# A change to a kernel

A Trainium2 kernel in raw Bass. Each change is traced through the code before it is run; then its result is given, and at the end why.

## The inputs

From the reference program:

~~~python
D_MODEL = 1024
BATCH = 1
SEQ = 1024
DEPTH = 1
D_MIX = D_MODEL
D_A = D_MIX // 2
D_B = D_MIX - D_A
CHUNK = 128
H_A = 4
HD_A = D_A // H_A
H_B = 4
HD_B = D_B // H_B
CONV_W = 31
D_FF = 4 * D_MODEL
IN_COLS = 2 * D_A + 2 * D_B
EPS = 1e-6
DEPTH_2 = 2
N_A_LAYERS = DEPTH_2 // 2
N_B_LAYERS = DEPTH_2 - N_A_LAYERS
QB = 128
DA_HEAD_DIM = 64
DA_HEADS = D_MODEL // (2 * DA_HEAD_DIM)
DA_QK = DA_HEADS * 2 * DA_HEAD_DIM
DA_V = DA_HEADS * 2 * DA_HEAD_DIM
DA_IN = 2 * DA_QK + DA_V + DA_V
LAMBDA_INIT = tuple(0.8 - 0.6 * math.exp(-0.3 * l) for l in range(N_A_LAYERS))
SB_HEAD_DIM = 64
SB_HEADS = D_MODEL // SB_HEAD_DIM
SB_W = SB_HEADS * SB_HEAD_DIM
SB_IN = SB_W + SB_W
ROPE_THETA = 500000.0
ROT_DIM = DA_HEAD_DIM // 4
RMS_EPS = 1e-6
_drawn_inputs = setup_inputs
def setup_inputs(seed=0):
    out = dict(first_inputs(seed))
    for name, value in second_inputs(seed + 1).items():
        if name != "x":
            out[name + "_2"] = value
    return out
def setup_inputs(seed=0):
    import zlib
    import numpy as np
    out = dict(_drawn_inputs(seed))
    spreads = {}
    factors = {'sgu_ln_g': 3.856,
     'sgu_ln_b': 8.0,
     'conv_ln_b': 4.939,
     'a_norm_2': 4.021,
     'a_q_norm_2': 8.0,
     'a_k_norm_2': 8.0,
     'a_lq1_2': 7.542,
     'a_lk1_2': 5.4,
     'a_lk2_2': 4.772,
     'a_subln_2': 6.245,
     'kv_norm_2': 7.005,
     'b_norm_2': 7.102}
    for name, (base, spread) in spreads.items():
        noise = np.random.default_rng([zlib.crc32(name.encode()), seed]).standard_normal(out[name].shape)
        drawn = base * np.exp(spread * noise) if base else spread * noise
        out[name] = __import__('jax').numpy.asarray(drawn.astype(out[name].dtype))
    for name, factor in factors.items():
        out[name] = (out[name] * factor).astype(out[name].dtype)
    return out
~~~

## The kernel

This version passes the check below. Parts that the changes do not touch are left out, as marked.

~~~python
import math
from contextlib import ExitStack
import concourse.bass as bass
from concourse import mybir
F32 = mybir.dt.float32
F16 = mybir.dt.float16
BF16 = mybir.dt.bfloat16
I32 = mybir.dt.int32
ALU = mybir.AluOpType
ACT = mybir.ActivationFunctionType
AX = mybir.AxisListType
P = 128
S = 1024
D = 1024
NT = S // P
# ... lines 16 to 31 left out
    def up(self, *key, by=1):
        self.n += by
        self.value[key] = self.n
        return self.sem, by
    def at(self, *key):
        return self.sem, self.value.get(key, 1)
    def last(self):
        return self.sem, self.n
class Nothing:
    def then_inc(self, sem, by):
        return self
# ... lines 43 to 45 left out
    def wait_ge(self, sem, value):
        if sem and self.passed.get(sem.name, 0) < value:
            self.passed[sem.name] = value
            if self.engine:
                self.engine.wait_ge(sem, value)
    def matmul(self, *a, **k):
        return self.engine.matmul(*a, **k) if self.engine else Nothing()
    def transpose(self, *a):
        return self.engine.transpose(*a) if self.engine else Nothing()
    def dma_start(self, *a):
        return self.engine.dma_start(*a) if self.engine else Nothing()
    def activation(self, *a, **k):
        return self.engine.activation(*a, **k) if self.engine else Nothing()
    def copy(self, *a):
        return self.engine.copy(*a) if self.engine else Nothing()
    def memset(self, *a):
        return self.engine.memset(*a) if self.engine else Nothing()
    def tensor_copy(self, *a):
        return self.engine.tensor_copy(*a) if self.engine else Nothing()
    def tensor_tensor(self, *a):
        return self.engine.tensor_tensor(*a) if self.engine else Nothing()
    def tensor_scalar(self, *a):
        return self.engine.tensor_scalar(*a) if self.engine else Nothing()
    def scalar_tensor_tensor(self, out, in0, scalar, in1, op0, op1):
        if not self.engine:
            return Nothing()
        return self.engine.scalar_tensor_tensor(out=out, in0=in0, scalar=scalar, in1=in1, op0=op0, op1=op1)
    def tensor_tensor_reduce(self, *a):
        return self.engine.tensor_tensor_reduce(*a) if self.engine else Nothing()
    def tensor_tensor_scan(self, *a):
        return self.engine.tensor_tensor_scan(*a) if self.engine else Nothing()
    def tensor_reduce(self, *a, **k):
        return self.engine.tensor_reduce(*a, **k) if self.engine else Nothing()
# ... lines 79 to 89 left out
        self.turn, self.place, self.held, self.before, self.emptied = 0, {}, {}, {}, {}
    def again(self):
        self.turn, self.held = 0, {}
    def take(self, key, among=range(8)):
        i = among[self.turn % len(among)]
        self.turn += 1
        return self.take_at(key, i)
    def take_at(self, key, i):
        self.place[key], self.before[key] = i, self.held.get(i)
        self.held[i] = key
        return self.aps[i]
    def ap(self, key):
        return self.aps[self.place.get(key, 0)]
    def empty(self, keys, signal, *mark):
        up = signal.up(*mark)
        for key in keys:
            self.emptied[key] = signal.last()
        return up
    def free(self, key):
        return self.emptied.get(self.before[key], (None, 0))
# ... lines 110 to 130 left out
def block_kernel(nc, A):
    ctx = ExitStack()
    with ctx:
        def sb(name, shape, dt=F32):
            return ctx.enter_context(nc.sbuf_tensor(name, shape, dt))
        signals = {}
        def sig(name):
            if name not in signals:
                signals[name] = Signal(ctx.enter_context(nc.semaphore("s_" + name)))
            return signals[name]
        R0 = sb("R0", [P, 8192])
        R1 = sb("R1", [P, 8192])
        R2 = sb("R2", [P, 8192])
        R3 = sb("R3", [P, 4096 + 4 * (S + PAD)])
        RG = sb("RG", [P, 16384])
        WS = RG[:, 8192:16384]
        ident = sb("ident", [P, P])
        ones = sb("ones", [P, P])
        OV = sb("OV", [P, 2304])
# ... lines 150 to 159 left out
        identb = sb("identb", [P, P], BF16)
        maskb = sb("maskb", [P, P], BF16)
# ... lines 162 to 175 left out
        PS = ctx.enter_context(nc.psum_tensor("PS", [P, 4096], F32))
        banks = Banks(PS)
        xs = nc.dram_tensor("xspill", [P, 8192], F32, kind="Internal").ap()
        xs2 = nc.dram_tensor("xspill2", [P, 8192], F32, kind="Internal").ap()
        HINV = scl[:, 0:6]
        ssc, osc, wsc, ainv = scl[:, 14:15], scl[:, 15:17], lamt[:, 6:8], scl[:, 17:18]
        ksc, zsc, nsc, vsc = (scl[:, 6 + 2 * i:8 + 2 * i] for i in range(4))
        def col(i, n=1):
            return scl[:, i:i + n]
        def w_col(i, j):
            return col(72 + 3 * (i % 4) + j)
        def w_inv(i):
            return col(48 + i % 3)
        def w_scale(i, j=0):
            return col(51 + 2 * (i % 3) + j)
# ... lines 191 to 207 left out
        def view_kt(R):
            return R[:, 0:8192].rearrange("p (k n) -> p k n", k=8)
# ... lines 210 to 224 left out
        def cols512(n):
            return slice(512 * n, 512 * n + 512)
# ... lines 227 to 239 left out
        V = R3[:, 0:4096].rearrange("p (t d) -> p t d", t=8)
# ... lines 241 to 251 left out
        SQF = [SQ2n, SQ1]
        QT = R2[:, :].bitcast(F16).rearrange("p (t s k q) -> p t s k q", t=8, s=2, k=8)
        KTt = R3[:, 0:8192].bitcast(F16).rearrange("p (s k n) -> p s k n", s=2, k=8)
        VV = R1[:, :].bitcast(F16).rearrange("p (s t d) -> p s t d", s=2, t=8)
        GG = R0[:, :].rearrange("p (t d) -> p t d", t=8)
        EA = [WS[:, 1024 * i:1024 * i + 1024] for i in range(3)]
        E2 = [WS[:, 3072 + 1024 * i:4096 + 1024 * i] for i in range(4)]
        AD = [a.bitcast(F16).rearrange("p (s n) -> p s n", s=2) for a in E2]
        AT = [a.bitcast(F16).rearrange("p (s j q) -> p s j q", s=2, j=8) for a in (OV[:, 0:1024], WS[:, 7168:8192])]
# ... lines 261 to 273 stand in the diff
        tile_first = [(mi, n) for mi in range(4) for n in range(2)]
# ... lines 275 to 281 stand in the diff
            return [("down", c, mi, n) for mi in range(8)]
        ff_middle = {c: down_order(c - 2, 0) + down_order(c - 2, 1) for c in range(2, 8)}
        ff_end = [down_order(6, 0), down_order(7, 0), down_order(6, 1) + down_order(7, 1)]
        def tensor(e):
            full = sig("bank_full")
            def product_t(i, m, n, rhs, key):
                b = banks.take(key)
                e.wait_ge(*sig("weight").at(i))
                e.wait_ge(*banks.free(key))
                last = 3 if w_wide(i) else 7
                for k in range(last + 1):
                    for ws, hs in ((0, 0), (0, 1), (1, 0)):
                        mm = e.matmul(b, w_half(i, ws)[:, k, 128 * m:128 * m + 128], rhs(k, n, hs),
                                      start=(k == 0 and ws + hs == 0), stop=(k == last and ws == 1))
                mm.then_inc(*full.up(*key))
                last_product[i] = key
            def product_n(i, t, key):
                b = banks.take(key)
                e.wait_ge(*sig("weight").at(i))
                e.wait_ge(*banks.free(key))
                for k in range(8):
                    for hs, ws in ((0, 0), (0, 1), (1, 0)):
                        mm = e.matmul(b, h_lhs(k, t, hs), w_half(i, ws)[:, k, :],
                                      start=(k == 0 and ws + hs == 0), stop=(k == 7 and hs == 1))
                mm.then_inc(*full.up(*key))
# ... lines 307 to 310 left out
            def sums(name, n, sq):
                b = banks.take(("sums", name, n))
                e.wait_ge(*sig("squares").at(name, n))
                e.wait_ge(*banks.free(("sums", name, n)))
                for t in range(4):
                    for k in range(2):
                        mm = e.matmul(b[:, t:t + 1], sq[:, k, 128 * t:128 * t + 128], ones[:, 0:1],
                                      start=(k == 0), stop=(k == 1))
                mm.then_inc(*full.up("sums", name, n))
            def spread(*key):
                b = banks.take(("spread",) + key)
                e.wait_ge(*sig("diagonal").at(*key))
                e.wait_ge(*banks.free(("spread",) + key))
                e.matmul(b, ones[:, :], dg[:, :, :].rearrange("p t q -> p (t q)"),
                         start=True, stop=True).then_inc(*full.up("spread", *key))
            for n in range(2):
                for k in range(8):
# ... lines 328 to 332 left out
                    for t in range(4):
                        mm = e.transpose(b[:, 128 * t:128 * t + 128], X0[:, 4 * n + t, 128 * k:128 * k + 128],
# ... lines 335 to 417 left out
            def up(c):
                for z, (mi, n) in enumerate(half_first):
                    if c == 0 and z == 1:
                        sums("norm2", 1, SQ2n)
                    if c == 0 and z == 3:
                        spread("norm2", 1)
                    wait_h("norm2", n)
                    product_t(UP[c], mi, n, h_rhs, ("up", c, mi, n))
# ... lines 426 to 511 left out
            for u in range(N + 4):
                if u < N:
                    i, h = da_units[u]
                    w = width(i)
                    for c in range(2):
# ... lines 517 to 524 left out
                        e.matmul(z[:, n - 128:n], identb[:, :], maskb[:, :], start=False, stop=True,
                                 skip_group_check=True).then_inc(*full.up("za", u, c))
                if u >= 4:
                    i, h = da_units[u - 4]
                    g, at = h // 4, AT[(u - 4) % 2]
                    if h % 4 == 0:
                        bo = banks.take_at(("pva", i, g), 6 + g)
                        e.wait_ge(*banks.free(("pva", i, g)))
                        e.wait_ge(*sig("bank_dve").at("vv", 1, NT - 1))
                    bo = banks.ap(("pva", i, g))
# ... lines 535 to 537 left out
                    for j in range(i + 1):
                        for a, b in ((0, 0), (0, 1), (1, 0)):
                            mm = e.matmul(bo[:, 128 * (h % 4):128 * (h % 4) + 128], at[:, a, j, :],
                                          VV[:, b, j, 128 * h:128 * h + 128],
                                          start=(j + a + b == 0), stop=(j == i and a == 1))
                    mm.then_inc(*full.up("pva", i, h))
# ... lines 544 to 558 left out
            for c in range(2):
                for z, (mi, n) in enumerate(half_first if c == 0 else tile_first):
# ... lines 561 to 564 left out
                    wait_h("kv_norm_2", n)
# ... lines 566 to 571 left out
            for c in range(2):
                for z, (mi, n) in enumerate(half_first if c == 0 else tile_first):
                    if c == 0 and z == 0:
                        spread("b_norm_2", 1)
                    wait_h("b_norm_2", n)
                    product_t(36 + c, mi, n, h_rhs, ("q2", c, mi, n))
# ... lines 578 to 587 stand in the diff
                        mm = e.transpose(b[:, 128 * k:128 * k + 128], GG[:, i, at:at + 128], ident[:, :])
# ... lines 589 to 635 stand in the diff
                    for k in range(4):
                        mm = e.transpose(b[:, 128 * k:128 * k + 128], XB3[:, 4 * c + k, 128 * t:128 * t + 128],
                                         ident[:, :])
                    mm.then_inc(*full.up("xr", t, c))
        def vector(e):
            full, step = sig("bank_full"), sig("dve_step")
            def measure(i):
                e.wait_ge(*sig("raw1" if i == 1 else "raw").at(i))
                e.tensor_reduce(w_col(i, 0), w_raw(i), AX.X, ALU.max,
                                apply_absolute_value=True).then_inc(*sig("w_peak").up(i))
            def power(inv, f, top, bits=14):
                e.tensor_scalar(inv, top, TINY, 2.0 ** -bits, ALU.max, ALU.mult).then_inc(*step.up())
                e.wait_ge(*step.last())
                e.tensor_scalar(inv.bitcast(I32), inv.bitcast(I32), EXPONENT, None,
                                ALU.bitwise_and).then_inc(*step.up())
                e.wait_ge(*step.last())
                return e.reciprocal(f, inv)
            def low_half(high, low, src, f):
                return e.scalar_tensor_tensor(low, src, f, high, ALU.mult, ALU.subtract)
            def convert(i):
                e.wait_ge(*sig("w_top").at(i))
                power(w_inv(i), w_col(i, 2), w_col(i, 1)).then_inc(*sig("w_factor").up(i))
                e.wait_ge(*sig("w_high").at(i))
                s = w_slot(i)
                low_half(s[:, 0:4096], s[:, 4096:8192], w_raw(i), w_col(i, 2)).then_inc(*sig("weight").up(i))
# ... lines 661 to 665 left out
            def scale(i, inv, j=0):
                e.wait_ge(*sig("weight").at(i))
                e.tensor_tensor(w_scale(i, j), w_inv(i), inv, ALU.mult).then_inc(*sig("w_scale").up(i, j))
            def h_scale(i, norm):
                at = NORM[norm]
                scale(i, HINV[:, at:at + 1])
# ... lines 672 to 717 left out
            def bank_low(key, dst):
                e.wait_ge(*sig("bank_high").at(*key))
                e.scalar_tensor_tensor(dst, banks.ap(key), 2.0 ** -20, bank_high(key), ALU.mult,
                                       ALU.subtract).then_inc(*banks.empty([key], sig("bank_dve"), *key))
# ... lines 722 to 732 left out
            e.tensor_copy(maskb[:, :], mq_t).then_inc(*sig("constants").up("mask_q"))
# ... lines 734 to 757 left out
            e.tensor_copy(bsK, line_t[:, 1536:2048]).then_inc(*sig("constants").up("sgu_b"))
# ... lines 759 to 761 left out
            e.tensor_scalar(subln, LB0[:, 384:512], 1.0 - LAM0, None, ALU.mult).then_inc(*sig("constants").up("subln"))
# ... lines 763 to 787 left out
            e.tensor_tensor(ssc, scl[:, 6:7], scl[:, 7:8], ALU.mult).then_inc(*sig("constants").up("ssc"))
# ... lines 789 to 1004 left out
            e.tensor_copy(identh, ident[:, :]).then_inc(*sig("constants").up("identh"))
# ... lines 1006 to 1055 left out
            def turned_pair(name, i, u, dst16, out):
                b = banks.ap((name, u, 0)).bitcast(F16).rearrange("p (s j q) -> p s j q", s=2, j=4)[:, :, 0:i + 1, :]
                e.wait_ge(*full.at(name, u, 1))
                e.tensor_copy(dst16[:, :, 0:i + 1, :], b).then_inc(*banks.empty([(name, u, 0)], out, u))
            def turned_half(name, i, u, s, dst16, out):
                b = banks.ap((name, u, s)).bitcast(F16).rearrange("p (j q) -> p j q", j=8)[:, 0:i + 1, :]
                e.wait_ge(*full.at(name, u, s))
                e.tensor_copy(dst16[:, s, 0:i + 1, :], b).then_inc(*banks.empty([(name, u, s)], out, *((u,) if s else (u, 0))))
# ... lines 1064 to 1163 left out
            for c in range(2):
# ... lines 1165 to 1174 left out
                e.tensor_scalar(ksc[:, c:c + 1], w_inv(32 + c), HINV[:, 4:5], 2.0 ** 37, ALU.mult,
                                ALU.mult).then_inc(*sig("ksc").up(c))
            def b_h(n, before):
                diagonal(before, ("b_norm_2", n), 4 * n)
                normalize("b_norm_2", n, X3, lambda k: OV[:, 512 * (k % 4):512 * (k % 4) + 512])
# ... lines 1180 to 1189 stand in the diff
                for z, (mi, n) in enumerate(half_first if c == 0 else tile_first):
                    if c == 0 and z == 0:
                        b_h(1, ("b_norm_2", 0))
                    feed(36 + c, z + 1)
                    bank_low(("q2", c, mi, n), Q2[:, 1, 4 * c + mi, cols512(n)])
# ... lines 1195 to 1199 left out
                e.tensor_scalar(nsc[:, c:c + 1], zsc[:, c:c + 1], -1.0, None, ALU.mult).then_inc(*sig("zsc").up(c))
            h_scale(38, "b_norm_2")
            h_scale(39, "b_norm_2")
            measure(40)
            convert(40)
# ... lines 1205 to 1277 stand in the diff
                e.wait_ge(*sig("w_factor").at(i))
                j = {40: 39, 41: 37, 31: 28}.get(i, i - 3)
                if j >= 0:
                    e.wait_ge(*full.at(*last_product.get(j, ())))
                if i == 31:
                    e.wait_ge(*full.at("pva", NT - 1, 7))
                    e.wait_ge(*sig("joined_a").at(63))
# ... lines 1285 to 1290 stand in the diff
                    convert(CONVERT[i, use])
            def squares(name, n, X, sq, *ready):
                for r in ready:
                    e.wait_ge(*r)
                e.activation(sq[:, 0:4, :], X[:, 0:4, cols512(n)], ACT.Square).then_inc(*sig("squares_act").up(name, n))
                e.wait_ge(*full.at("sums", name, n))
                e.wait_ge(*sig("constants").at("eps"))
                e.activation(st[:, 4 * n:4 * n + 4], banks.ap(("sums", name, n))[:, 0:4], ACT.Sqrt, bias=epst[:, 0:1],
                             scale=1.0 / D).then_inc(*banks.empty([("sums", name, n)], sig("root"), name, n))
            def normalize(name, n, sq, *ready):
                for r in ready:
                    e.wait_ge(*r)
                for k in range(8):
                    e.wait_ge(*sig("h_raw").at(name, n, k))
                    e.copy(HT[:, 4 * n:4 * n + 4, 0, k, :], tokens4(sq(k))).then_inc(*sig("h_high").up(name, n, k))
            def bank_high_act(key):
                e.wait_ge(*full.at(*key))
                e.activation(bank_high(key), banks.ap(key), ACT.Copy, scale=2.0 ** -20).then_inc(
                    *sig("bank_high").up(*key))
            e.dma_start(ident[:, :], A["c_ident"]).then_inc(*sig("ident_in").up(by=16))
# ... lines 1311 to 1327 left out
            for n in range(2):
                for k in range(0, 8, 2):
                    e.wait_ge(*full.at("xt", n, k))
                    e.copy(XT[:, k, cols512(n)], banks.ap(("xt", n, k))).then_inc(
# ... lines 1332 to 1339 left out
            def scaled_taps(k):
                for m, w in taps_act[:k]:
# ... lines 1342 to 1347 left out
                    e.activation(R2[:, 2048 + 1024 * j:3072 + 1024 * j], G[:, m, w:w + S], ACT.Copy,
                                 scale=taps[:, 4 * w + m:4 * w + m + 1]).then_inc(*sig("tap").up(m, w))
# ... lines 1350 to 1443 left out
            def up(c):
                for z in range(8):
                    if c == 0 and z == 1:
                        squares("norm2", 1, XT, SQ2n, sig("bank_dve").at("out", 1, 3, 1), sig("mix_low").at(1, 6))
                    if c == 0 and z == 3:
                        normalize("norm2", 1, lambda k: SQ2n[:, k, :])
                    feed(UP[c], z + 1)
                    for y in range(z + 1) if c == 0 and z == 3 else [z] if c or z > 3 else []:
                        ff_relu(c, y)
# ... lines 1453 to 1562 left out
            for u in range(N + 4):
# ... lines 1564 to 1582 left out
                if u >= 4 and da_units[u - 4][1] % 4 == 3:
                    i, h = da_units[u - 4]
                    g = h // 4
                    bo = banks.ap(("pva", i, g))
# ... lines 1587 to 1591 left out
                    e.activation(OO[:, 1024 * i + 512 * g:1024 * i + 512 * g + 512], bo, ACT.Copy,
                                 scale=osc[:, g:g + 1]).then_inc(*banks.empty([("pva", i, g)], sig("o_out"), i, g))
                if 3 <= u < N + 3:
                    v = u - 3
                    i = da_units[v][0]
                    if i >= 4 or v % 2 == 0:
                        if v >= 2:
                            e.wait_ge(*full.at("pva", *da_units[v - 2]))
                        if i >= 4:
                            b = banks.ap(("ta", v, 0)).bitcast(F16).rearrange("p (j q) -> p j q", j=8)[:, 0:i + 1, :]
                            e.wait_ge(*full.at("ta", v, 0))
                            e.copy(AT[v % 2][:, 0, 0:i + 1, :], b).then_inc(
                                *banks.empty([("ta", v, 0)], sig("turned_a_act"), v))
                        else:
                            b = banks.ap(("ta", v, 0)).bitcast(F16).rearrange("p (s j q) -> p s j q", s=2, j=4)
                            e.wait_ge(*full.at("ta", v, 1))
                            e.copy(AT[v % 2][:, :, 0:i + 1, :], b[:, :, 0:i + 1, :]).then_inc(
# ... lines 1609 to 1635 left out
            for t in range(NT):
                for c in range(2):
                    feed(34 + c, t + 1)
# ... lines 1639 to 1645 stand in the diff
                for z, (mi, n) in enumerate(half_first if c == 0 else tile_first):
                    if c == 0 and z == 0:
                        normalize("b_norm_2", 1, lambda k: OV[:, 512 * (k % 4):512 * (k % 4) + 512], full.at("v2", 1, 7))
# ... lines 1649 to 1654 left out
            e.dma_start(OV[:, 2048:2176], A["c_ms"]).then_inc(*sig("mask_in").up(by=16))
            for t in range(NT):
                for c in range(2):
                    key = ("g2", t, c)
                    e.wait_ge(*full.at("g2", t, 1))
                    e.wait_ge(*sig("w_scale").at(38 + c, 0))
                    e.activation(GG[:, t, cols512(c)], banks.ap(key), ACT.Silu, scale=w_scale(38 + c)).then_inc(
                        *banks.empty([key], sig("bank_act"), *key))
            convert(40)
            def gate_high(i):
# ... lines 1665 to 1717 stand in the diff
            def measure(i):
                e.wait_ge(*sig("w_peak").at(i))
                across(w_col(i, 1), w_col(i, 0)).then_inc(*sig("w_top").up(i))
# ... lines 1721 to 1723 left out
            def normalize(name, n, sq):
                for k in range(1, 8, 2):
                    e.wait_ge(*sig("h_high").at(name, n, k))
                    e.tensor_tensor(HT[:, 4 * n:4 * n + 4, 1, k, :], tokens4(sq(k)), HT[:, 4 * n:4 * n + 4, 0, k, :],
                                    ALU.subtract).then_inc(*sig("h_low_pool").up(name, n, k))
            e.wait_ge(*sig("gain_peak").at())
            across(scl[:, 12:18], scl[:, 6:12]).then_inc(*sig("gain_top").up())
# ... lines 1731 to 1775 left out
            def up(c):
                for z in range(8):
                    if c == 0 and z == 3:
                        normalize("norm2", 1, lambda k: SQ2n[:, k, :])
                    feed(UP[c], z + 1)
                e.wait_ge(*sig("ff_peak").at(c))
                across(col(121 + c % 2), col(112 + c % 2)).then_inc(*sig("ff_top").up(c))
# ... lines 1783 to 1821 left out
            for t in range(NT):
                if t == NT - 1:
                    measure(30)
                gg = GG[:, t, :].rearrange("p (h e) -> p h e", h=8)
# ... lines 1826 to 1828 left out
            def finish_tile(i):
# ... lines 1830 to 1837 left out
                e.tensor_tensor(o, o, GG[:, i, :], ALU.mult).then_inc(*sig("o_gated_pool").up(i))
            def finish_peak(bt4):
                e.wait_ge(*sig("o_peak").at(bt4))
                across(col(124), col(123)).then_inc(*sig("o_top").up(bt4))
            N = len(da_units)
            for u in range(N + 4):
                if 2 <= u < N + 2:
# ... lines 1845 to 1847 left out
                    e.tensor_tensor(AD[v % 4][:, 1, 0:w], EA[v % 3][:, 0:w], AD[v % 4][:, 0, 0:w],
                                    ALU.subtract).then_inc(*sig("split_a").up(v))
# ... lines 1850 to 1866 left out
            for t in range(NT):
                for c in range(2):
                    feed(34 + c, t + 1)
                if t == 4:
                    normalize("b_norm_2", 0, lambda k: OV[:, 512 * (k % 4):512 * (k % 4) + 512])
            normalize("b_norm_2", 1, lambda k: OV[:, 512 * (k % 4):512 * (k % 4) + 512])
            for c in range(2):
# ... lines 1874 to 1891 stand in the diff
                name = "raw1" if i == 1 else "raw"
                if i > 1:
                    e.wait_ge(*sig("weight").at(0 if i == 2 else i - 1))
# ... lines 1895 to 1904 left out
            e.wait_ge(*sig("bank_full").at("za", 63, 1))
            e.wait_ge(*sig("spilled").at())
# ... lines 1907 to 1921 stand in the diff
        def bank_high(key):
# ... lines 1923 to 1930 stand in the diff
            return QT[:, t, s, 4 * c:4 * c + 4, :] if which == 0 else KTt[:, s, 4 * c:4 * c + 4, 128 * t:128 * t + 128]
        for program in (tensor, vector, scalar, gpsimd, sync):
# ... lines 1933 to 1938 left out
        def _(e):
            sync(Program(e))
        @block.scalar
        def _(e):
            scalar(Program(e))
        @block.vector
        def _(e):
            vector(Program(e))
        @block.gpsimd
        def _(e):
            gpsimd(Program(e))
        @block.tensor
        def _(e):
# ... lines 1952 to 1956 left out
def constants():
# ... lines 1958 to 1960 left out
    row, col = i[:, None], i[None, :]
# ... lines 1962 to 1989 left out
~~~

## The check

Each version is built for the chip and then run in the instruction-level simulator with its race detector on. The run must end, and the outputs must be finite and agree with the reference within bounds. A version can fail by a data race, a semaphore race, a deadlock, NaN or inf, wrong values, a read of memory that it has not written, or a refusal by the build. The simulator fills memory that was never written with NaN and refuses most reads of bytes that still belong to an earlier tile.

## Change 1, to the kernel above

~~~diff
--- before.py
+++ after.py
@@ -261,13 +261,11 @@
         OO = R2
         X3 = view_kt(R3)
         K2 = R1[:, :].bitcast(F16).rearrange("p (s k n) -> p s k n", s=2, k=8)
-        V2 = R2[:, :].bitcast(F16).rearrange("p (s t d) -> p s t d", s=2, t=8)
+        V2 = view_kt(R2)
         Q2 = R3[:, 0:8192].bitcast(F16).rearrange("p (s k n) -> p s k n", s=2, k=8)
-        EB = [WS[:, 1024 * i:1024 * i + 1024] for i in range(3)]
-        EC = [WS[:, 3072 + 1025 * i:3072 + 1025 * i + 1025] for i in range(4)]
-        AH = [c[:, 0:1024].bitcast(F16).rearrange("p (s n) -> p s n", s=2) for c in EC]
-        AT2 = [OV[:, 1024 * i:1024 * i + 1024].bitcast(F16).rearrange("p (s j q) -> p s j q", s=2, j=8)
-               for i in range(2)]
+        EB = [WS[:, 1024 * i:1024 * i + 1024] for i in range(4)]
+        EC = [WS[:, 4096 + 1024 * i:5120 + 1024 * i] for i in range(3)]
+        AT2 = [OV[:, 1024 * i:1024 * i + 1024] for i in range(2)]
         XB3 = view_kt(R1)
         OUT = [R3[:, 1024 * i:1024 * i + 1024] for i in range(8)]
         half_first = [(mi, n) for n in range(2) for mi in range(4)]
@@ -275,7 +273,23 @@
         q_units = [(c, t) for c in range(2) for t in range(4)] + [(c, t) for c in range(2) for t in range(4, 8)]
         qk_units = [(0, c, t) for c, t in q_units] + [(1, c, t) for c in range(2) for t in range(NT)]
         da_units = [(i, h) for i in range(NT) for h in range(8)]
-        sb_units = [(i, h) for i in range(NT) for h in range(16)]
+        sb_groups = [(i, [*range(h, h + n, 2), *range(h + 1, h + n, 2)]) for i in range(NT)
+                     for n in [(8, 4, 2, 2, 1, 1, 1, 1)[i]] for h in range(0, 16, n)]
+        sb_last = {i: max(u for u, (j, _) in enumerate(sb_groups) if j == i) for i in range(NT)}
+        def sb_pitch(i):
+            return (128, 256, 512, 512)[i] if i < 4 else 1024
+        def sb_scores(u):
+            i, hs = sb_groups[u]
+            z = PS[:, 1024 * (u % 3):1024 * (u % 3) + len(hs) * sb_pitch(i)]
+            return z.rearrange("p (h k) -> p h k", h=len(hs))[:, :, 0:width(i)]
+        def by_head(buffer, u):
+            i, hs = sb_groups[u]
+            return buffer[:, 0:len(hs) * width(i)].rearrange("p (h k) -> p h k", h=len(hs))
+        def halves(n):
+            return [(s, 512 * s, min(512, n - 512 * s)) for s in range((n + 511) // 512)]
+        def sb_halves(u):
+            i, hs = sb_groups[u]
+            return halves(len(hs) * width(i))
         def width(i):
             return 128 * (i + 1)
         def down_order(c, n):
@@ -578,10 +592,10 @@
             for t in range(NT):
                 for c in range(2):
                     product_n(38 + c, t, ("g2", t, c))
-            def gate_turn(i, among):
+            def gate_turn(i):
                 for g in range(2):
-                    b = banks.take(("gt", i, g), among)
-                    e.wait_ge(*sig("bank_dve").at("pvb", i, g))
+                    b = banks.take(("gt", i, g))
+                    e.wait_ge(*sig("g_gated").at(i, g))
                     e.wait_ge(*banks.free(("gt", i, g)))
                     for k in range(4):
                         at = 512 * g + 128 * k
@@ -589,47 +603,79 @@
                     mm.then_inc(*full.up("gt", i, g))
             e.wait_ge(*sig("constants").at("mask_s"))
             e.wait_ge(*sig("bank_dve").at("q2", 1, 3, 1))
-            N = len(sb_units)
-            for u in range(N + 4):
-                if u < N:
-                    i, h = sb_units[u]
-                    w, c = width(i), u % 2
-                    pr = slice(64 * (h % 2), 64 * (h % 2) + 64)
+            def scores(groups):
+                items = []
+                for u in groups:
+                    i, hs = sb_groups[u]
+                    for q in range(0, len(hs) * sb_pitch(i), 512):
+                        banks.take_at(("zb", u, q), 2 * (u % 3) + q // 512)
+                        e.wait_ge(*banks.free(("zb", u, q)))
+                    n, z = len(hs), sb_scores(u)
+                    order = [x for y in range(n // 2) for x in (y, y + n // 2)] or [0]
+                    items += [(u, i, hs[x], z[:, x, :]) for x in order]
+                for two in range(0, len(items), 2):
+                    pair = items[two:two + 2]
+                    w = width(pair[0][1])
                     for q in range(0, w, 512):
                         n = min(512, w - q)
-                        z = banks.take_at(("zb", u, q), 2 * c + q // 512)
-                        e.wait_ge(*banks.free(("zb", u, q)))
                         for a, b in ((0, 0), (0, 1), (1, 0)):
-                            e.matmul(z[:, 0:n], Q2[pr, a, h // 2, 128 * i:128 * i + 128], K2[pr, b, h // 2, q:q + n],
-                                     start=(a + b == 0), stop=(a == 1))
-                    e.matmul(z[:, n - 128:n], identb[:, :], maskb[:, :], start=False, stop=True,
-                             skip_group_check=True).then_inc(*full.up("zb", u))
-                if u >= 4:
-                    i, h = sb_units[u - 4]
-                    g, at = h // 8, AT2[(u - 4) % 2]
-                    if h % 8 == 0:
-                        banks.take_at(("pvb", i, g), 6 + g)
-                        e.wait_ge(*banks.free(("pvb", i, g)))
-                        e.wait_ge(*sig("bank_dve").at("v2", 1, NT - 1))
-                    bo = banks.ap(("pvb", i, g))
-                    e.wait_ge(*sig("turned_b_act").at(u - 4) if i < 4 and u % 2 == 0 else sig("turned_b_dve").at(u - 4))
-                    for j in range(i + 1):
-                        for a, b in ((0, 0), (0, 1), (1, 0)):
-                            mm = e.matmul(bo[:, 64 * (h % 8):64 * (h % 8) + 64], at[:, a, j, :],
-                                          V2[:, b, j, 64 * h:64 * h + 64],
-                                          start=(j + a + b == 0), stop=(j == i and a == 1))
-                    mm.then_inc(*full.up("pvb", i, h))
-                    if h == 3 and i > 0:
-                        gate_turn(i - 1, (4, 5))
-                if 3 <= u < N + 3:
-                    e.wait_ge(*sig("split_b").at(u - 3))
-                    turn("tb", sb_units[u - 3][0], u - 3, AH[(u - 3) % 4])
-            for t in range(NT):
-                if t == 1:
-                    gate_turn(7, range(8))
-                for c in range(2):
+                            for u, i, h, z in pair:
+                                pr = slice(64 * (h % 2), 64 * (h % 2) + 64)
+                                e.matmul(z[:, q:q + n], Q2[pr, a, h // 2, 128 * i:128 * i + 128],
+                                         K2[pr, b, h // 2, q:q + n], start=(a + b == 0), stop=(a == 1))
+                    for u, i, h, z in pair:
+                        mm = e.matmul(z[:, w - 128:w], identb[:, :], maskb[:, :], start=False, stop=True,
+                                      skip_group_check=True)
+                        if two + 2 >= len(items) or len(groups) == 2:
+                            if u != groups[0] or len(groups) == 1 or len(pair) == 2:
+                                last = mm
+                                done.append((u, last))
+                for u in groups:
+                    [mm for v, mm in done if v == u][-1].then_inc(*full.up("zb", u))
+                done.clear()
+            done = []
+            N = len(sb_groups)
+            scores([0])
+            for u in range(N + 2):
+                if u + 1 < N:
+                    if sb_groups[u + 1][0] < 4:
+                        scores([u + 1])
+                    elif u % 2:
+                        scores([u + 1, u + 2])
+                for part in range(2):
+                    if 1 <= u < N + 1 and part < len(sb_halves(u - 1)):
+                        v = u - 1
+                        s, at, n = sb_halves(v)[part]
+                        b = banks.take_at(("tb", v, s), 6)
+                        e.wait_ge(*sig("joined_b").at(v))
+                        e.wait_ge(*banks.free(("tb", v, s)))
+                        for x in range(0, n, 128):
+                            mm = e.transpose(b[:, x:x + 128], EB[v % 4][:, at + x:at + x + 128], ident[:, :])
+                        mm.then_inc(*full.up("tb", v, s))
+                    if part == 0 and u >= 2:
+                        v = u - 2
+                        i, hs = sb_groups[v]
+                        for x, h in enumerate(hs):
+                            g = h // 8
+                            if h % 8 == 0:
+                                banks.take_at(("pvb", i, g), 7)
+                                e.wait_ge(*banks.free(("pvb", i, g)))
+                                e.wait_ge(*sig("bank_act").at("v2", 1, NT - 1))
+                            bo = banks.ap(("pvb", i, g))
+                            for j in range(i + 1):
+                                at = width(i) * x + 128 * j
+                                e.wait_ge(*sig("turned_b").at(v, at // 512))
+                                mm = e.matmul(bo[:, 64 * (h % 8):64 * (h % 8) + 64], AT2[v % 2][:, at:at + 128],
+                                              V2[:, j, 64 * h:64 * h + 64], start=(j == 0), stop=(j == i))
+                        mm.then_inc(*full.up("pvb", i, hs[-1]))
+            gate_turn(0)
+            gate_turn(1)
+            for c in range(2):
+                for t in range(NT):
                     e.wait_ge(*sig("bank_dve").at("gt", t, 1))
                     product_n(40 + c, t, ("fo", t, c))
+                    if c == 0 and t + 2 < NT:
+                        gate_turn(t + 2)
                     b = banks.take(("xr", t, c))
                     e.wait_ge(*sig(f"x_back{t // 2}").at())
                     e.wait_ge(*banks.free(("xr", t, c)))
@@ -1180,10 +1226,8 @@
             for t in range(NT):
                 for c in range(2):
                     feed(34 + c, t + 1)
-                    bank_low(("v2", c, t), V2[:, 1, t, cols512(c)])
                     if t == 0:
-                        e.tensor_scalar(vsc[:, c:c + 1], w_inv(34 + c), HINV[:, 4:5], 2.0 ** 6, ALU.mult,
-                                        ALU.mult).then_inc(*sig("vsc").up(c))
+                        h_scale(34 + c, "kv_norm_2")
                 if t == 4:
                     b_h(0, ("kv_norm_2", 1))
             for c in range(2):
@@ -1205,73 +1249,67 @@
             e.wait_ge(*sig("mask_in").at())
             e.wait_ge(*full.at("g2", NT - 1, 1))
             e.tensor_copy(maskb[:, :], OV[:, 2048:2176]).then_inc(*sig("constants").up("mask_s"))
-            for i in range(4):
-                e.memset(EC[i][:, 1024:1025], 2.0 ** 14).then_inc(*sig("constants").up("scan_start"))
             def gate_low(i):
                 for g in range(2):
                     key = ("gt", i, g)
                     e.wait_ge(*sig("g_high").at(i, g))
                     low_half(HT[:, i, 0, 4 * g:4 * g + 4, :], HT[:, i, 1, 4 * g:4 * g + 4, :],
-                             banks.ap(key).rearrange("p (k q) -> p k q", k=4), col(88 + i % 2)).then_inc(
+                             banks.ap(key).rearrange("p (k q) -> p k q", k=4), col(40 + i)).then_inc(
                         *banks.empty([key], sig("bank_dve"), *key))
             def gate_factor(i):
                 e.wait_ge(*sig("g_top").at(i))
-                power(col(63 + i), col(88 + i % 2), col(86 + i % 2)).then_inc(*sig("g_factor").up(i))
-            N = len(sb_units)
-            for u in range(N + 4):
-                if 1 <= u < N + 1:
-                    v = u - 1
-                    w = width(sb_units[v][0])
-                    lo, eb, ec = 1024 - w, EB[v % 3], EC[v % 4]
-                    back = ec[:, lo + 1:1025][:, ::-1]
-                    e.wait_ge(*sig("one_minus").at(v))
-                    e.wait_ge(*sig("constants").at("scan_start"))
-                    e.tensor_tensor_scan(back, back, back, 1.0, ALU.mult, ALU.bypass).then_inc(*step.up())
-                    e.wait_ge(*sig("beta").at(v))
+                power(col(63 + i), col(40 + i), col(32 + i)).then_inc(*sig("g_factor").up(i))
+            N = len(sb_groups)
+            for u in range(N + 3):
+                if u < N:
+                    i, hs = sb_groups[u]
+                    w, n = width(i), len(hs)
+                    e.wait_ge(*sig("one_minus").at(u))
+                    for x in range(n):
+                        back = EC[u % 3][:, w * x + 1:w * x + w][:, ::-1]
+                        scan = e.tensor_tensor_scan(back, back, back, 1.0, ALU.mult, ALU.bypass)
+                    scan.then_inc(*step.up())
+                if u >= 3:
+                    i, hs = sb_groups[u - 3]
+                    if hs[-1] % 8 == 7:
+                        g = hs[-1] // 8
+                        gg = GG[:, i, cols512(g)]
+                        e.wait_ge(*full.at("pvb", i, hs[-1]))
+                        e.wait_ge(*sig("bank_act").at("g2", i, 1))
+                        e.tensor_tensor(gg, banks.ap(("pvb", i, g)), gg, ALU.mult).then_inc(
+                            *banks.empty([("pvb", i, g)], sig("g_gated"), i, g))
+                if u < N:
+                    i, hs = sb_groups[u]
+                    w = width(i)
+                    eb, ec = by_head(EB[u % 4], u)[:, :, 0:w - 1], by_head(EC[u % 3], u)[:, :, 1:w]
+                    e.wait_ge(*sig("beta").at(u))
                     e.wait_ge(*step.last())
-                    e.tensor_tensor(eb[:, 0:w], eb[:, 0:w], ec[:, lo + 1:1025], ALU.mult).then_inc(*sig("joined_b").up(v))
-                if u >= 4:
-                    i, h = sb_units[u - 4]
-                    if h % 8 == 7:
-                        g = h // 8
-                        gg = GG[:, i, cols512(g)]
-                        e.wait_ge(*full.at("pvb", i, h))
-                        e.wait_ge(*sig("bank_act").at("g2", i, 1))
-                        e.wait_ge(*sig("vsc").at(g))
-                        e.scalar_tensor_tensor(gg, banks.ap(("pvb", i, g)), vsc[:, g:g + 1], gg, ALU.mult,
-                                               ALU.mult).then_inc(*banks.empty([("pvb", i, g)], sig("bank_dve"), "pvb", i, g))
-                    if h == 15:
-                        e.wait_ge(*sig("bank_dve").last())
-                        e.tensor_reduce(col(84 + i % 2), GG[:, i, :], AX.X, ALU.max,
-                                        apply_absolute_value=True).then_inc(*sig("g_peak").up(i))
-                    if h == 3 and i > 0:
-                        gate_factor(i - 1)
-                        gate_low(i - 1)
-                if 3 <= u < N + 3:
-                    v = u - 3
-                    i = sb_units[v][0]
-                    if v >= 2:
-                        e.wait_ge(*full.at("pvb", *sb_units[v - 2]))
-                    if i >= 4:
-                        turned_half("tb", i, v, 0, AT2[v % 2], sig("turned_b_dve"))
-                        turned_half("tb", i, v, 1, AT2[v % 2], sig("turned_b_dve"))
-                    elif v % 2:
-                        turned_pair("tb", i, v, AT2[v % 2], sig("turned_b_dve"))
-            measure(41)
-            convert(41)
-            for t in range(NT):
-                if t == 1:
-                    gate_factor(7)
-                    gate_low(7)
-                for c in range(2):
+                    e.tensor_tensor(eb, eb, ec, ALU.mult).then_inc(*sig("joined_b").up(u))
+                if u >= 3 and sb_groups[u - 3][1][-1] == 15:
+                    i = sb_groups[u - 3][0]
+                    e.wait_ge(*sig("g_gated").at(i, 1))
+                    e.tensor_reduce(col(24 + i), GG[:, i, :], AX.X, ALU.max,
+                                    apply_absolute_value=True).then_inc(*sig("g_peak").up(i))
+            for i in range(2):
+                gate_factor(i)
+                gate_low(i)
+            for c in range(2):
+                for t in range(NT):
                     cc = col(96 + 2 * t + c)
                     e.wait_ge(*sig("weight").at(40 + c))
                     e.tensor_tensor(cc, w_inv(40 + c), col(63 + t), ALU.mult).then_inc(*sig("out_scale").up(t, c))
+                    if c == 0 and t + 2 < NT:
+                        gate_factor(t + 2)
+                        gate_low(t + 2)
                     o = OUT[t][:, cols512(c)]
                     e.wait_ge(*full.at("xr", t, c))
                     e.wait_ge(*sig("bank_act").at("fo", t, c))
                     e.tensor_tensor(o, banks.ap(("xr", t, c)), o, ALU.add).then_inc(
                         *banks.empty([("xr", t, c)], sig("bank_dve"), "xr", t, c))
+                    if (c, t) == (0, 1):
+                        measure(41)
+                    if (c, t) == (0, 3):
+                        convert(41)
         def scalar(e):
             full = sig("bank_full")
             def convert(i):
@@ -1285,6 +1323,7 @@
                     e.wait_ge(*sig("split_a").at(63))
                 if i == 41:
                     e.wait_ge(*full.at("pvb", NT - 1, 15))
+                    e.wait_ge(*sig("joined_b").at(len(sb_groups) - 1))
                 e.activation(w_slot(i)[:, 0:4096], w_raw(i), ACT.Copy, scale=w_col(i, 2)).then_inc(*sig("w_high").up(i))
             def feed(i, use):
                 if (i, use) in CONVERT:
@@ -1639,7 +1678,10 @@
                     if (t, c) == (0, 0):
                         e.wait_ge(*sig("h_low_dve").at("kv_norm_2", 1, 6))
                         e.wait_ge(*sig("h_low_pool").at("kv_norm_2", 1, 7))
-                    bank_high_act(("v2", c, t))
+                    e.wait_ge(*full.at("v2", c, t))
+                    e.wait_ge(*sig("w_scale").at(34 + c, 0))
+                    e.activation(V2[:, t, cols512(c)], banks.ap(("v2", c, t)), ACT.Copy, scale=w_scale(34 + c)).then_inc(
+                        *banks.empty([("v2", c, t)], sig("bank_act"), "v2", c, t))
                 if t == 4:
                     normalize("b_norm_2", 0, lambda k: OV[:, 512 * (k % 4):512 * (k % 4) + 512], full.at("v2", 1, 3))
             for c in range(2):
@@ -1665,53 +1707,49 @@
                 e.wait_ge(*sig("g_factor").at(i))
                 for g in range(2):
                     key = ("gt", i, g)
-                    e.wait_ge(*full.at("gt", i, 1))
+                    e.wait_ge(*full.at(*key))
                     e.activation(HT[:, i, 0, 4 * g:4 * g + 4, :], banks.ap(key).rearrange("p (k q) -> p k q", k=4),
-                                 ACT.Copy, scale=col(88 + i % 2)).then_inc(*sig("g_high").up(i, g))
-            N = len(sb_units)
-            for u in range(N + 4):
+                                 ACT.Copy, scale=col(40 + i)).then_inc(*sig("g_high").up(i, g))
+            def turned(v, part):
+                if 0 <= v < N and part < len(sb_halves(v)):
+                    s, at, n = sb_halves(v)[part]
+                    e.wait_ge(*full.at("tb", v, s))
+                    if v >= 2:
+                        i, hs = sb_groups[v - 2]
+                        e.wait_ge(*full.at("pvb", i, hs[-1]))
+                    e.copy(AT2[v % 2][:, at:at + n], banks.ap(("tb", v, s))[:, 0:n]).then_inc(
+                        *banks.empty([("tb", v, s)], sig("turned_b"), v, s))
+            N = len(sb_groups)
+            for u in range(N + 2):
                 if u < N:
-                    i, h = sb_units[u]
-                    w, g = width(i), h // 8
-                    z = PS[:, 1024 * (u % 2):1024 * (u % 2) + 1024]
+                    i, hs = sb_groups[u]
+                    g, held = hs[0] // 8, [("zb", u, q) for q in range(0, len(hs) * sb_pitch(i), 512)]
                     e.wait_ge(*full.at("zb", u))
                     e.wait_ge(*sig("zsc").at(1))
+                    if u >= 3:
+                        e.wait_ge(*sig("joined_b").at(u - 3))
+                    e.activation(by_head(EC[u % 3], u), sb_scores(u), ACT.Sigmoid, scale=nsc[:, g:g + 1]).then_inc(
+                        *sig("one_minus").up(u))
+                turned(u - 2, 1)
+                if u < N:
                     if u >= 4:
                         e.wait_ge(*full.at("tb", u - 4, 1))
-                    e.activation(EC[u % 4][:, 1024 - w:1024], z[:, 0:w], ACT.Sigmoid, scale=nsc[:, g:g + 1]).then_inc(
-                        *sig("one_minus").up(u))
-                    if u >= 3:
-                        e.wait_ge(*sig("split_b").at(u - 3))
-                    held = [("zb", u, q) for q in range(0, w, 512)]
-                    e.activation(EB[u % 3][:, 0:w], z[:, 0:w], ACT.Sigmoid, scale=zsc[:, g:g + 1]).then_inc(
+                    e.activation(by_head(EB[u % 4], u), sb_scores(u), ACT.Sigmoid, scale=zsc[:, g:g + 1]).then_inc(
                         *banks.empty(held, sig("beta"), u))
-                if 1 <= u < N + 1:
-                    v = u - 1
-                    w = width(sb_units[v][0])
-                    e.wait_ge(*sig("joined_b").at(v))
-                    e.copy(AH[v % 4][:, 0, 0:w], EB[v % 3][:, 0:w]).then_inc(*sig("high_b").up(v))
-                if u >= 4 and sb_units[u - 4][1] == 3 and sb_units[u - 4][0] > 0:
-                    gate_high(sb_units[u - 4][0] - 1)
-                if 3 <= u < N + 3:
-                    v = u - 3
-                    i = sb_units[v][0]
-                    if i < 4 and v % 2 == 0:
-                        b = banks.ap(("tb", v, 0)).bitcast(F16).rearrange("p (s j q) -> p s j q", s=2, j=4)
-                        if v >= 2:
-                            e.wait_ge(*full.at("pvb", *sb_units[v - 2]))
-                        e.wait_ge(*full.at("tb", v, 1))
-                        e.copy(AT2[v % 2][:, :, 0:i + 1, :], b[:, :, 0:i + 1, :]).then_inc(
-                            *banks.empty([("tb", v, 0)], sig("turned_b_act"), v))
-            convert(41)
-            for t in range(NT):
-                if t == 1:
-                    gate_high(7)
-                for c in range(2):
+                turned(u - 1, 0)
+            gate_high(0)
+            gate_high(1)
+            for c in range(2):
+                for t in range(NT):
+                    if c == 0 and t + 2 < NT:
+                        gate_high(t + 2)
                     key = ("fo", t, c)
                     e.wait_ge(*full.at(*key))
                     e.wait_ge(*sig("out_scale").at(t, c))
                     e.activation(OUT[t][:, cols512(c)], banks.ap(key), ACT.Copy,
                                  scale=col(96 + 2 * t + c)).then_inc(*banks.empty([key], sig("bank_act"), *key))
+                    if (c, t) == (0, 3):
+                        convert(41)
         def gpsimd(e):
             def across(top, peak):
                 return e.partition_all_reduce(top, peak, P, bass.bass_isa.ReduceOp.max)
@@ -1874,18 +1912,9 @@
                 for z in range(8):
                     feed(36 + c, z + 1)
             measure(40)
-            N = len(sb_units)
-            for u in range(N + 4):
-                if 1 <= u < N + 1:
-                    v = u - 1
-                    w = width(sb_units[v][0])
-                    e.wait_ge(*sig("high_b").at(v))
-                    e.tensor_tensor(AH[v % 4][:, 1, 0:w], EB[v % 3][:, 0:w], AH[v % 4][:, 0, 0:w],
-                                    ALU.subtract).then_inc(*sig("split_b").up(v))
-                if u >= 4 and sb_units[u - 4][1] == 15:
-                    i = sb_units[u - 4][0]
-                    e.wait_ge(*sig("g_peak").at(i))
-                    across(col(86 + i % 2), col(84 + i % 2)).then_inc(*sig("g_top").up(i))
+            for i in range(NT):
+                e.wait_ge(*sig("g_peak").at(i))
+                across(col(32 + i), col(24 + i)).then_inc(*sig("g_top").up(i))
             measure(41)
         def sync(e):
             def load(i):
@@ -1907,15 +1936,15 @@
             e.dma_start(R3[:, 0:8192], xs).then_inc(*sig("x_back").up(by=16))
             for i in range(32, 42):
                 load(i)
-            e.wait_ge(*sig("bank_full").at("zb", 127))
+            e.wait_ge(*sig("bank_full").at("zb", len(sb_groups) - 1))
             e.wait_ge(*sig("spilled2").at())
             for i in range(4):
                 e.dma_start(XB3[:, :, 256 * i:256 * i + 256],
                             xs2.rearrange("p (k n) -> p k n", k=8)[:, :, 256 * i:256 * i + 256]).then_inc(
                     *sig(f"x_back{i}").up(by=16))
             od = A["out"][0].rearrange("(t p) d -> p t d", p=P)
-            for t in range(NT):
-                for c in range(2):
+            for c in range(2):
+                for t in range(NT):
                     e.wait_ge(*sig("bank_dve").at("xr", t, c))
                     e.dma_start(od[:, t, cols512(c)], OUT[t][:, cols512(c)]).then_inc(*sig("out").up(by=16))
             e.wait_ge(*sig("out").last())
@@ -1923,8 +1952,6 @@
             name, c, *at = key
             if name == "vv":
                 return VV[:, 0, at[0], cols512(c)]
-            if name == "v2":
-                return V2[:, 0, at[0], cols512(c)]
             return (K2 if name == "k2" else Q2)[:, 0, 4 * c + at[0], cols512(at[1])]
         def qk_dst(u, s):
             which, c, t = qk_units[u]
~~~

### Trace

1. The hunks in order.
- Views: `V2` becomes fp32 over all of `R2`. `EB` is four and `EC` three 1024-column pieces of `WS`, and `AT2` is two fp32 pieces of `OV`.
- `sb_groups`, `sb_pitch`, `sb_scores`, `by_head` and `sb_halves` are new.
- PE: `gate_turn` waits on `g_gated`. Scores use banks 0..5, `tb` bank 6 and `pvb` bank 7, and the tail is c-outer.
- Vector: `h_scale(34 + c)` replaces `vsc`; scan, join and gating are rewritten; gate scalars move to columns 24..47.
- Scalar: v2 is evacuated in fp32, and `turned`, `gate_high` and `convert(41)` change. Gpsimd: the splits go. Sync: waits on `zb` of the last group and stores c-outer. `bank_high` loses v2.

2. Groups. n is 8,4,2,2,1,1,1,1, so there are 2+4+8+8+64 = 86. The i=0 heads are [0,2,4,6,1,3,5,7] and the i=1 heads are [0,2,1,3] and [4,6,5,7]. Every eighth head closes with `hs[-1] % 8 == 7`, and head 0 or 8 comes first in its half. Packed widths are 1024, 1024, 768, 1024, 640, 768, 896 and 1024, all above 512, so each group has exactly two halves. That makes `full.at("tb", u - 4, 1)` always real.

3. Do two row tiles ever write one bank? Heads of a pair use partitions 0..63 and 64..127. For i=0 the pair is x=0 and x=4, at offsets 0 and 512. For i=1 it is x=0 and x=2 at pitch 256, again 512 apart; for i=2,3 the pitch is 512. For i>=4 the pair is two groups with different u%3. Within a pair the banks always differ, and a later group on the same banks first waits in `banks.free`. The mask matmul uses all rows, so it shares row groups with both sides.

4. Are accumulation bits lost? The PSUM page of the Trainium skill says a first matmul clears bits over the whole bank. For i=0, head 2 starts at column 128 only after head 0's three products and its mask matmul. With w=768 the mask writes 640..767, inside the bank started at q=512. In `pvb` each head runs all its j before the next head starts. No open sum is cut.

5. Increments in `scores`. For one group, the final pair appends twice and `[-1]` is the last mask matmul. For `[22,23]` each gets its own mask matmul, in PE order. At u=20 `scores([21])` runs, at u=21 `scores([22, 23])`, at u=22 nothing, and at u=83 `scores([84, 85])`. All 86 are covered once.

6. Deadlock, middle trip u=23. PE wants banks for 24 and 25, so beta(21) and beta(22). Scalar trip 22 needs zb(22), joined(19), tb(20,1) from PE trip 21, and tb(18,1), all earlier. PE then writes tb(22,0), needing joined(22) and tb(21,1) emptied. `turned(21, 1)` sits in scalar trip 23 after one_minus(23), whose scores are already issued. PV of 21 needs both halves of turned_b(21), also available by then. tb(22,1) needs `turned(22, 0)`, at the end of scalar trip 23, whose waits PE has already met.

7. Bank 7 serves both halves. Head 8 belongs to group v and PE trip v+2, and waits for `g_gated`(i,0). Vector does that in trip v+2, before `beta`, after one_minus(v+2) and PV of v-1. Those are already issued. Last trips: PE u=87 does PV of 85, scalar u=87 does `turned(85, 1)`, vector u=88 gates 85. The chain ends.

8. Buffer reuse. EC[u%3] is rewritten after joined(u-3), its last reader. EB[u%4] waits for tb(u-4,1), behind which both transpose halves are complete because matmuls complete in order. AT2[v%2] waits for PV of v-2, signalled on the last matmul. Scalar reads a score bank twice and frees it on the second. Bank 6 is rewritten only after the copy empties it.

9. Scan values. Earlier a 2^14 cell seeded the chain and v was stored by 2^-20, with 2^6 restored in `vsc`. Now the scan starts at 1.0 over w-1 elements, `EC[w*x+1 : w*x+w]` reversed. The join multiplies eb[0:w-1] by ec[1:w], and the last eb keeps factor 1. v carries only `w_scale`. The factors 14-20+6 cancelled to zero, so the scale agrees, provided `NORM["kv_norm_2"]` is 4; that line is left out, but `ksc` uses `HINV[:, 4:5]` for the same norm.

10. Only the last of n scans increments `step`. Vector is strict FIFO and the regions are disjoint; the join waits on `step.last()`. Is a semaphore on the last enough for the earlier ones? The vector page says the next operation does not start until the pipe empties, and the last scan's increment lies behind them. Its warning about stale same-engine reads concerns a missing semaphore, and one is present. The write to `GG` and its reduce are separated by `g_gated`(i,1).

11. Layout. Block `width(i) * x + 128 * j` matches how `by_head` packs scores and how the transposes copy 128-column blocks. Half `at // 512` matches `turned_b`(v,s). The fp32 stationary 128x128 with fp32 moving 128x64 is legal. Gating takes one PSUM tensor input and one SBUF.

12. v2 evacuation. Scalar waits for w_scale(34+c), which vector makes in t=0 after `feed`; scalar performs its own `feed` first, so conversions cannot cross. The old code read `w_inv(35)` at the same point, so its conversion precedes it. w_scale(35) and w_scale(38) share column 55: `h_scale(38)` follows the q2 `bank_low` calls, which wait on scalar work after all v2 reads. Vector no longer waits on v2 before `b_h(0)`; HT low halves still follow `h_high`, which waits for v2(1,3).

13. Tail. With base a, gt0 and gt1 take a..a+3, fo0 a+4, gt2 a+5,a+6, xr0 a+7, fo1 a, gt3 a+1,a+2, xr1 a+3. Each reuse waits for an earlier evacuation. Vector t=0: out_scale, factor(2), low(2); scalar begins t=0 with `gate_high(2)`; PE issues gt2 before xr0. These meet. `convert(41)` follows fo(3,0) on scalar and xr(3,0) on vector, while w_top(41) comes after gpsimd's eight g_top. Weight 41 is first needed at c=1.

14. Slot 41 in `WS`: the last PV covers EB. XB3 over K2 waits for zb(85). OUT over Q2 comes after all scores. Store order follows the increments. Columns 24..47 of `scl` have other owners, if any, only in lines left out.

15. No printed line gives a failure. The riskiest new access is bank 7 shared by both head halves, closed by `banks.free(("pvb", i, g))` on `g_gated`; next are the unseen owners of columns 24..47. The forecast is a pass.

Verdict before the run: it passes the check (chance of passing: 82 in 100).

### Result

The version failed with a data race.

~~~text
RaceCondition: Single-core race (core 0)
WRITE(R0) without proper synchronization with prior op READ(R0) which is PE instruction #12162, but this WRITE is only synchronized with PE instructions through #12161.
Prior Instruction I-21075 :  PE Matmult out=[dt.float32@PS_set+2048:[[4096, 128], [1, 128]]] in=[dt.float32@ident_set:[[128, 128], [1, 128]], dt.float32@R0_set+512:[[8192, 128], [1, 128]]] start_tensor_calc=True stop_tensor_calc=True is_transpose=True tile_size=(128, 128) tile_position=(0, 0) 
Current Instruction I-6646 : DVE TensorScalarPtr wait:S[s_g_high]>=1 out=[dt.float16@R0_set+1024:[[16384, 128], [1, 512]]] in=[dt.float32@PS_set+1536:[[4096, 128], [1, 512]], dt.float32@scl_set+40:[[128, 128], [1, 1]], dt.float16@R0_set:[[16384, 128], [1, 512]]] op0=AluOpType.mult reverse0=False op1=AluOpType.subtract reverse1=False apply_transpose=False is_tensor_scalar_addr=False is_scalar_tensor_tensor=True is_tensor_tensor_scan=False negate_second_output=False  update:S[s_bank_dve]++1
~~~

## Trying a fix

The message pairs PE #12162, a transpose reading `R0` at fp32 column 512 into PS column 2048, with a DVE write of `R0` at fp16 offset 1024, length 512, which is fp32 columns 512..767. The latter is `gate_low(0)` for g=0: its low half, `HT[:, 0, 1, 0:4, :]`, overlays the `GG` columns that `gate_turn(0)` still transposes for g=1. `gate_high` changed its wait from `full.at("gt", i, 1)` to `full.at(*key)`, so ("gt", 0, 0) alone releases the g=0 high copy, and `g_high` then releases DVE. The overlap repeats for every i. A repair must hold both writers of a tile until all eight transposes finish. Restoring the wait in `gate_high` does so for the high copies directly and for `gate_low` through `g_high`.

~~~diff
--- before.py
+++ after.py
@@ -1708,5 +1708,5 @@
                 for g in range(2):
                     key = ("gt", i, g)
-                    e.wait_ge(*full.at(*key))
+                    e.wait_ge(*full.at("gt", i, 1))
                     e.activation(HT[:, i, 0, 4 * g:4 * g + 4, :], banks.ap(key).rearrange("p (k q) -> p k q", k=4),
                                  ACT.Copy, scale=col(40 + i)).then_inc(*sig("g_high").up(i, g))
~~~

PE increments `bank_full` for ("gt", i, 1) only after both groups of transposes, so neither fp16 half can overwrite `GG` early. `gate_turn` never needs its own tile's high copy between g=0 and g=1, and the two groups take different banks, so the wait adds no cycle. Other tiles lie in disjoint columns of `R0`. What remains is an unseen tail fault, such as the later conversion of weight 41, or numbers hidden by the first stop. Chance of passing: 87 in 100.

The patched version passed the check.

The run confirms the cause: one restored wait let the whole check pass, though the patched version was not run on a chip. The patch cures the fault. "A repair must hold both writers" is too wide: only the g=0 low half lacked order. Waiting in `gate_low` before its g=0 write would also do. The definition of `HT` is among the lines left out; its place in `R0` is read from the message. The patch gives up overlap between the g=0 high copy and the g=1 transposes.

## Why change 1 failed

The deciding rule comes from the message and from the Trainium skill's architecture overview: engines run independently, and unsynchronised access to the same memory is a real hazard. Before the change, `gate_high` waited for both groups of transposes ahead of either half, and the low halves inherited that order. A chip could therefore transpose overwritten gate values; whether its timing ever does so is not run.

The trace in hindsight. Step 13 is where it went wrong. It counted banks and checked that `gate_high` and `gate_low` meet the PE order, but never asked which SBUF bytes they write. Step 1 noted only that `gate_high` changes; no step quoted the removed wait or asked why g=0 had waited for the other bank.

Printed code gave a hint. The g2 writer waits for `full.at("g2", t, 1)` even when c is 0, a sign that `GG[:, t]` overlays the `HT` tile still feeding the second product. Step 15's forecast of a pass falls with step 13; step 15 should have named the narrowed wait and the left-out place of `HT` among its risks.

Step 10 also leaned on half of a page: the vector page adds that a next operation that is not held starts earlier. The patched version keeps that scan sequence.

To carry over. When a wait on a later key is narrowed to a per-half key before an in-place conversion, list the bytes that each half writes, including those of the next engine released by it, against the bytes that the other half's reader still needs.
